# A change to a kernel

A Trainium2 kernel in raw Bass. Each change is traced through the code before it is run; then its result is given, and at the end why.

## The inputs

From the reference program:

~~~python
D_MODEL = 2048
BATCH = 1
SEQ = 512
DEPTH = 1
GRID_W = 64
CTX_LEN = 256
MLA_HEADS = 6
MLA_NOPE = 128
MLA_ROPE = 64
MLA_V = 128
MLA_Q_LORA = 512
MLA_KV_LORA = 256
ML_HEADS = 4
ML_DH = 192
ML_CHUNK = 64
ML_CONV = 3
NA_HEADS = 4
NA_DH = 128
NA_KR = 8
NA_KC = 16
D_FF = 256 * ((8 * D_MODEL // 3 + 255) // 256)
FFN_CONV = 3
ROPE_BASE = 10000.0
EPS = 1e-6
Q_BLOCK = 128
N_MOD = 6
MLA_W = MLA_HEADS * MLA_V
ML_W = ML_HEADS * ML_DH
NA_W = NA_HEADS * NA_DH
D_MIX = MLA_W + ML_W + NA_W
IN_SIZES = (MLA_Q_LORA, MLA_KV_LORA, MLA_ROPE, ML_W, ML_W, ML_W, ML_W, 2 * ML_HEADS, 2 * ML_HEADS, NA_W, NA_W, NA_W)
D_IN = sum(IN_SIZES)
IN_OFFSETS = tuple(sum(IN_SIZES[:i + 1]) for i in range(len(IN_SIZES) - 1))
kernel_name = 'hybrid_mla_mlstm_natten_convffn_dit'
_drawn_inputs = setup_inputs
def setup_inputs(seed: int = 0) -> dict:
    key = jax.random.key(seed)
    ks = jax.random.split(key, 25)
    f32 = jnp.float32
    L = DEPTH
    def nrm(i, shape, scale):
        return jax.random.normal(ks[i], shape, f32) * scale
    return {
        'x': nrm(0, (BATCH, SEQ, D_MODEL), 1.0),
        'c': nrm(1, (BATCH, D_MODEL), 1.0),
        'ctx': nrm(2, (BATCH, CTX_LEN, D_MODEL), 1.0),
        'c_ctx': nrm(3, (D_MODEL,), 1.0),
        'ada_w': nrm(4, (L, D_MODEL, N_MOD * D_MODEL), 0.5 * D_MODEL ** -0.5),
        'ada_b': nrm(5, (L, N_MOD * D_MODEL), 0.02),
        'norm1_g': 1.0 + nrm(6, (L, D_MODEL), 0.02),
        'norm2_g': 1.0 + nrm(7, (L, D_MODEL), 0.02),
        'w_in': nrm(8, (L, D_MODEL, D_IN), D_MODEL ** -0.5),
        'mla_q_norm': 1.0 + nrm(9, (L, MLA_Q_LORA), 0.02),
        'mla_kv_norm': 1.0 + nrm(10, (L, MLA_KV_LORA), 0.02),
        'mla_w_uq': nrm(11, (L, MLA_Q_LORA, MLA_HEADS * (MLA_NOPE + MLA_ROPE)), MLA_Q_LORA ** -0.5),
        'mla_w_uk': nrm(12, (L, MLA_KV_LORA, MLA_HEADS * MLA_NOPE), MLA_KV_LORA ** -0.5),
        'mla_w_uv': nrm(13, (L, MLA_KV_LORA, MLA_HEADS * MLA_V), MLA_KV_LORA ** -0.5),
        'ml_conv_w': nrm(14, (L, ML_CONV, 2 * ML_W), ML_CONV ** -0.5),
        'ml_conv_b': nrm(15, (L, 2 * ML_W), 0.02),
        'ml_i_bias': nrm(16, (L, 2, ML_HEADS), 0.1),
        'ml_f_bias': jnp.linspace(3.0, 6.0, ML_HEADS, dtype=f32) + nrm(17, (L, 2, ML_HEADS), 0.1),
        'na_rpb': nrm(18, (L, NA_HEADS, 2 * NA_KR - 1, 2 * NA_KC - 1), 0.1),
        'w_out': nrm(19, (L, D_MIX, D_MODEL), D_MIX ** -0.5),
        'ffn_w_up': nrm(20, (L, D_MODEL, 2 * D_FF), D_MODEL ** -0.5),
        'ffn_conv_w': nrm(21, (L, FFN_CONV, 2 * D_FF), FFN_CONV ** -0.5),
        'ffn_conv_b': nrm(22, (L, 2 * D_FF), 0.02),
        'ffn_w_down': nrm(23, (L, D_FF, D_MODEL), D_FF ** -0.5),
        'final_norm_g': 1.0 + nrm(24, (D_MODEL,), 0.02),
    }
def setup_inputs(seed=0):
    import zlib
    import numpy as np
    out = dict(_drawn_inputs(seed))
    spreads = {}
    factors = {'ctx': 3.367,
     'ada_b': 2.983,
     'norm1_g': 8.0,
     'norm2_g': 8.0,
     'mla_q_norm': 8.0,
     'mla_kv_norm': 8.0,
     'mla_w_uq': 3.843,
     'mla_w_uk': 4.146,
     'ml_conv_w': 2.955,
     'ml_conv_b': 64.0,
     'ml_i_bias': 28.896,
     'na_rpb': 8.0,
     'ffn_conv_b': 8.0,
     'final_norm_g': 8.212}
    for name, (base, spread) in spreads.items():
        noise = np.random.default_rng([zlib.crc32(name.encode()), seed]).standard_normal(out[name].shape)
        drawn = base * np.exp(spread * noise) if base else spread * noise
        out[name] = __import__('jax').numpy.asarray(drawn.astype(out[name].dtype))
    for name, factor in factors.items():
        out[name] = (out[name] * factor).astype(out[name].dtype)
    return out
~~~

## The kernel

This version passes the check below. Parts that the changes do not touch are left out, as marked.

~~~python
from contextlib import ExitStack
import concourse.bass as bass
from concourse import mybir
F32 = mybir.dt.float32
F32R = mybir.dt.float32r
ACT = mybir.ActivationFunctionType
ALU = mybir.AluOpType
AX_X = mybir.AxisListType.X
P = 128
DM, SEQ, CTX = 2048, 512, 256
TOK = SEQ + CTX
KT = DM // P
GRID_W = 64
ROWS = SEQ // GRID_W
MLA_H, NOPE, ROPE, MLA_V, Q_LORA, KV_LORA = 6, 128, 64, 128, 512, 256
ML_H, ML_D = 4, 192
ML_W = ML_H * ML_D
HALF = ML_D // 2
NA_H, NA_D, NA_KR, NA_KC = 4, 128, 8, 16
# ... lines 20 to 23 left out
GT = FT // GROUPS
# ... lines 25 to 29 left out
QT = SEQ // P
KEYT = TOK // P
RPB_W = 128
RPB_C0 = GRID_W - 1 - (NA_KC - 1)
NA_QC, NA_WC = GRID_W // QT, 2 * NA_KC
NA_LOC = ROWS * NA_WC
NA_KEYS = NA_LOC + CTX
# ... lines 37 to 88 left out
def build_program(nc, A, out):
    outer = ExitStack()
    with outer:
        def sb(name, shape, dt=F32, ctx=outer):
            return ctx.enter_context(nc.sbuf_tensor(name, shape, dt))
        def ps(name, shape, ctx):
            return ctx.enter_context(nc.psum_tensor(name, shape, F32))
        def sem(name):
            return outer.enter_context(nc.semaphore(name))
# ... lines 98 to 115 left out
                   w_ld=sem("a_weights_loaded"), q_ld=sem("a_q_loaded"), k_ld=sem("a_kv_loaded"), qg_ok=sem("a_q_g_done"),
                   sq_ok=sem("a_square_done"), qs_ok=sem("a_q_square_summed"))
        x_both = ground.at("x_both", [P, 2, KT, SEQ], T_X, F32R)
        early = dict(x_both=x_both, x_hi=x_both[:, 0, :, :], x_lo=x_both[:, 1, :, :],
                     x_raw=ground.at("x_under_low", [P, KT, SEQ], T_X + 32768),
                     raw=ground.at("f_raw0", [P, KT, P], T_W0), w_hi=ground.at("f_hi0", [P, KT, P], T_W0 + 8192, F32R),
                     w_lo=ground.at("f_lo0", [P, KT, P], T_W0 + 16384, F32R),
                     w_ld=sem("f_w_loaded0"), hi_ok=sem("f_hi_done"), lo_ok=sem("f_lo_done"),
                     mh_ok=sem("o_mix_hi_done"), ml_ok=sem("o_mix_lo_done"))
        front = ExitStack()
        spent = []
        def front_sem(name):
            spent.append(front.enter_context(nc.semaphore(name)))
            return spent[-1]
        ends = stage_front(nc, A, sb, ps, front_sem, sem, proj, vtok, ones, eps, mod, bias_ada, g1col, g2col, gfcol, sc_ffn, lat)
        stage_mix(nc, A, sb, ps, sem, proj, vtok, mix, ones, eps, front, spent, ends, lat, early)
        stage_tail(nc, A, out, ground, ps, sem, ones, eps, mod, sc_ffn, gfcol, early)
def stage_front(nc, A, sb, ps, sem, pool_sem, proj, vtok, ones, eps, mod, bias_ada, g1col, g2col, gfcol, sc_ffn, lat):
# ... lines 134 to 139 left out
    with ExitStack() as ctx:
        start = nc.sbuf_base
        hn = sb("hn", [P, 2, KT, TOK], F32R, ctx)
# ... lines 143 to 145 left out
        ring = sb("i_ring", [P, RING, HB * 2 * P], F32, ctx)
        raw = [sb(f"i_raw{s}", [P, KT, P], F32, ctx) for s in range(2)]
        w_hi = [sb(f"i_hi{s}", [P, KT, P], F32R, ctx) for s in range(2)]
        w_lo = [sb(f"i_lo{s}", [P, KT, P], F32R, ctx) for s in range(2)]
        both_sums = nc.alloc_sbuf_tensor_at("n_sums", [P, 2, TOK], F32, offset=nc.sbuf_base - 2 * KT * P * 4)
        st = [sb(f"i_stage{s}", [P, TOK], F32, ctx) for s in range(2)]
        vs = sb("i_vals", [P, KEYT, P], F32, ctx)
# ... lines 153 to 159 left out
        pt = [ps(f"i_ps{s}", [P, 1024], ctx) for s in range(2)]
# ... lines 161 to 197 left out
        lo_ok = sem("i_lo_done")
# ... lines 199 to 218 left out
        PAIRS = REST // 2
        MID = (NB - NFB) // 2
        slot_free, done, last = [], [0, 0], [None, None]
# ... lines 222 to 229 left out
        with nc.Block() as block:
            def load(sp, u, s):
                if positive(u - 1):
                    sp.wait_ge(lo_ok, u - 1)
# ... lines 234 to 266 left out
            def _(pool):
# ... lines 268 to 275 left out
                pool.dma_start(ident2[:, :], A["ident"]).then_inc(c_ld, 16)
# ... lines 277 to 294 left out
            def split_hi(act, u, s, i):
# ... lines 296 to 298 left out
                nc.scalar.activation(w_hi[s][:, :, :], raw[s][:, :, :], ACT.Copy).then_inc(hi_ok, 1)
# ... lines 300 to 306 left out
            def context_low(act, u):
                if width_of(u) == TOK:
# ... lines 309 to 311 left out
                    nc.scalar.activation(st[slot][:, SEQ:TOK], pt[s][:, TOK:1024], ACT.Copy).then_inc(low_ok, 1)
# ... lines 313 to 352 left out
            def first_out(act, e, n):
# ... lines 354 to 360 left out
                if n < 2:
                    nc.scalar.activation(t[:, :], pt[n][:, 0:TOK], ACT.Copy).then_inc(ev_ok, 1)
                elif n < NFB:
                    nc.scalar.activation(t[:, 0:SEQ], px[:, n - 2, :], ACT.Copy).then_inc(half_ok, 1)
                    nc.scalar.activation(t[:, SEQ:TOK], pt[n - 2][:, TOK:1024], ACT.Copy).then_inc(ev_ok, 1)
# ... lines 366 to 445 left out
            def split_lo(dve, u, s):
# ... lines 447 to 449 left out
                nc.vector.tensor_tensor(w_lo[s][:, :, :], raw[s][:, :, :], w_hi[s][:, :, :].bitcast(F32),
                                        ALU.subtract).then_inc(lo_ok, 1)
# ... lines 452 to 462 left out
            def _(dve):
# ... lines 464 to 517 left out
                def context(u):
                    if width_of(u) == TOK:
                        s, slot = u % 2, (u + NF) % 2
                        dve.wait_ge(low_ok, u + 1)
                        nc.vector.tensor_tensor(pt[s][:, SEQ:TOK], pt[s][:, SEQ:TOK], st[slot][:, SEQ:TOK], ALU.add).then_inc(ctx_ok, 1)
# ... lines 523 to 573 left out
            def product(pe, i, s, both):
                u = 2 * i + s
                pe.wait_ge(lo_ok, u + 1)
                if isinstance(u, int) and u < 2:
                    pe.wait_ge(ev_ok, 2 * (u + 1))
                else:
                    pe.wait_ge(ps_ok[s], i)
                trio = ((w_hi, hn_hi), (w_hi, hn_lo), (w_lo, hn_hi))
                if not both:
                    for k in range(KT):
                        for n, (w, x) in enumerate(trio):
                            mm = nc.tensor.matmul(pt[s][:, 0:SEQ], w[s][:, k, :], x[:, k, 0:SEQ], start=(k == 0 and n == 0),
                                                  stop=(k == KT - 1 and n == 2))
                else:
                    halves = pt[s][:, SEQ:1024].rearrange("p (a t) -> p a t", a=2)
                    for k in range(KT):
                        for n, (w, x) in enumerate(trio):
                            nc.tensor.matmul(pt[s][:, 0:SEQ], w[s][:, k, :], x[:, k, 0:SEQ], start=(k == 0 and n == 0),
                                             stop=(k == KT - 1 and n == 2))
                            if n == 0:
                                nc.tensor.matmul(halves, w[s][:, k, :], hn[:, :, k, SEQ:TOK], start=(k == 0), stop=False,
                                                 skip_group_check=True)
                    for k in range(KT):
                        mm = nc.tensor.matmul(pt[s][:, SEQ:TOK], w_lo[s][:, k, :], hn_hi[:, k, SEQ:TOK], start=False,
                                              stop=(k == KT - 1), skip_group_check=True)
                mm.then_inc(mm_ok, 1)
# ... lines 600 to 639 left out
            def _(pe):
# ... lines 641 to 692 left out
                def ada_rows(r):
# ... lines 694 to 697 left out
                    for n in range(2):
                        for g in range(4):
                            a = r * 1024 + n * 512
                            mm = nc.tensor.matmul(px[32 * g:32 * g + 32, n, :], ones[:, 0:32], acc[g][:, a:a + 512],
                                                  start=True, stop=True, skip_group_check=True)
# ... lines 703 to 712 left out
                product(pe, KT + 1, 0, False)
                ada_turn(0)
                ada_rows(1)
                product(pe, KT + 1, 1, False)
                ada_turn(1)
                product(pe, KT + 2, 0, False)
                product(pe, KT + 2, 1, False)
    return ends
SM_AT = 58368
ML_AT = 99840
RING_AT = ML_AT + 81920
WORK_AT = 47360
# ... lines 725 to 731 stand in the diff
    rrow = nc.dram_tensor("rrow", [2 * ML_H, KEYT, SEQ], F32, kind="Internal").ap()
    with ExitStack() as ctx:
        ident = sb("m_ident", [P, P], F32, ctx)
        ccol = sb("l_ccol", [P, KEYT + QT, 36], F32, ctx)
        rqs = sb("a_q_scale", [P, QT], F32, ctx)
        whole = sb("m_arena", [P, ARENA // 4], F32, ctx)
        arena = Arena(nc, nc.sbuf_base - ARENA, ARENA)
        ml = dict(q=arena.at("l_q", [HALF, 2 * ML_H, SEQ], ML_AT + 40960),
                  k=arena.at("l_k", [HALF, 2 * ML_H, TOK], ML_AT),
                  og=arena.at("l_o", [HALF, 2 * ML_H, SEQ], ML_AT + 24576),
                  v=arena.at("l_v", [P, KEYT, ML_H, ML_D + 1], ML_AT + 57344),
# ... lines 743 to 745 left out
        na = dict(q=arena.at("n_q", [P, NA_H, SEQ], 0), k=arena.at("n_k", [P, NA_H, TOK], 8192),
                  slab=arena.at("n_slab", [P, NA_H, 3, ROWS, NA_WC], 20480),
                  ext=arena.at("n_slab_wide", [P, NA_ROWS, NA_EXT], 32768),
                  win=arena.at("n_window", [P, 3, NA_WC], 43520),
                  vw=arena.at("n_v_windows", [P, QT, 2, NA_W], NSM_AT + 28928),
                  vc=arena.at("n_v_context", [P, CTX // P, NA_W], NSM_AT + 45312))
        rows_st = sem("l_rows_stored")
        mla = stage_mla(nc, A, arena, ps, sem, proj, ones, eps, ident, rqs, rows_st, front, spent, ends, ml, lat)
        stage_heads(nc, A, arena, ps, sem, proj, vtok, mix, ident, ones, rqs, rows_st, mla, ml, na, early)
def stage_mla(nc, A, arena, ps, sem, proj, ones, eps, ident, rqs, rows_st, front, spent, ends, ml, lat):
# ... lines 756 to 818 left out
    with ExitStack() as c2:
# ... lines 820 to 822 left out
        with nc.Block() as block:
            @block.sync
            def _(sp):
# ... lines 826 to 838 left out
                sp.dma_start(ident[:, :], A["ident"]).then_inc(r_ld, 16)
# ... lines 840 to 924 left out
            def _(dve):
# ... lines 926 to 1006 left out
                for st in range(KEYT):
                    early = st + T0 if st < QT else st - QT
                    nc.vector.tensor_tensor(
                        R[0:4, st, :].rearrange("r (t c) -> r t c", c=P), B[0:4, CTX:TOK].rearrange("r (t c) -> r t c", c=P),
                        base[0:4, T0:KEYT, early:early + 1].to_broadcast([4, QT, P]), ALU.add).then_inc(r_ok, 1)
# ... lines 1012 to 1015 left out
            def _(pe):
                for j, (kind, n) in enumerate(JOBS):
# ... lines 1018 to 1036 left out
                    for k in range(QK if kind[0] == "q" else KK):
# ... lines 1038 to 1042 left out
                        elif kind == "qr":
                            mm = nc.tensor.matmul(pj[j % 2][:, 0:SEQ], wr[:, k, 2 * n:2 * n + 2, :].rearrange("p a b -> p (a b)"),
                                                  qg[:, k, :], start=(k == 0), stop=(k == QK - 1))
                        elif kind == "kn":
# ... lines 1047 to 1056 left out
                    if (kind, n) == ("v", KEYT - 3):
                        pe.wait_ge(c_ok, 4)
                        for st in range(KEYT):
                            mm = nc.tensor.transpose(c_ps[:, st * 36:(st + 1) * 36], cnat[:, st * P:(st + 1) * P],
                                                     ident[0:36, 0:36])
                        pe.wait_ge(em_ok, 2)
                        for t in range(QT):
                            mm = nc.tensor.transpose(c_ps[:, (KEYT + t) * 36:(KEYT + t + 1) * 36], emr[:, t * P:(t + 1) * P],
                                                     ident[0:36, 0:36])
                        mm.then_inc(ct, 1)
        front.close()
    return q_n, q_s, k_n, k_rh, k_rl, v, qs_ld, kl_ok
def stage_heads(nc, A, arena, ps, sem, proj, vtok, mix, ident, ones, rqs, rows_st, mla, ml, na, early):
    with ExitStack() as ctx:
        banks = ps("m_banks", [P, 8, SEQ], ctx)
        def bank(a, n=1):
            return banks[:, a:a + n, :].rearrange("p a t -> p (a t)")
        q_n, q_s, k_n, k_rh, k_rl, v, qs_ld, kl_ok = mla
        def mla_score(mm, s, h, t):
            at = slice(t * P, (t + 1) * P)
            for a, b in ((0, SEQ), (SEQ, TOK)):
                mm(s[:, a:b], q_n[:, h, at], k_n[:, h, a:b], start=True, stop=False)
                mm(s[:, a:b], q_s[:, h, at], k_rh[:, a:b], start=False, stop=False)
                last = mm(s[:, a:b], q_s[:, h, at], k_rl[:, a:b], start=False, stop=True)
            return last
        x_hi, x_lo, x_raw = early["x_hi"], early["x_lo"], early["x_raw"]
        w_hi, w_lo, w_raw = early["w_hi"], early["w_lo"], early["raw"]
        ml_ld = sem("l_operands_loaded")
        og_ld = ml["og_ld"] = sem("l_output_gates_loaded")
        na_ld = sem("n2_loaded")
        nv_ld = sem("n2_values_loaded")
        nb_ld = sem("n2_bias_loaded")
        bb = sem("n2_bias_masked")
        mix_ld = [sem(f"o_mix_loaded{n}") for n in range(2)]
# ... lines 1091 to 1097 stand in the diff
        def from_block(ap):
            return ap.rearrange("p (b r c) -> p r b c", r=ROWS, b=QT)
        with nc.Block() as block:
            @block.sync
            def _(sp):
# ... lines 1103 to 1109 left out
                sp.dma_start(ml["causal"][:, :, :], A["causal"]).then_inc(two.c_ld, 16)
                for n in range(SLOTS_R):
                    two.load_rows(sp, n)
# ... lines 1113 to 1116 left out
                parts = [(na["q"][:, :, :], proj[row_of(O_NQ):row_of(O_NQ) + NA_W, 0:SEQ].rearrange("(a p) t -> p a t", p=P), na_ld)]
                parts += [(na["k"][:, 2 * n:2 * n + 2, :], proj[row_of(O_NK) + 2 * n * P:row_of(O_NK) + (2 * n + 2) * P, :].rearrange(
                    "(a p) t -> p a t", p=P), na_ld) for n in range(2)]
                parts.append((na["win"][:, :, :], A["window"], nb_ld))
# ... lines 1121 to 1131 left out
                sp.wait_ge(two.s_ok, two.UNITS)
                sp.wait_ge(two.hg_ok, 2 * (ML_H - 2))
                for b in range(QT):
                    for i in range(4):
                        src = bass.AP(vtok.tensor, (GRID_W * i + NA_FROM[b]) * V_COLS + ML_W,
                                      [[V_COLS, NA_WC], [4 * GRID_W * V_COLS, 2], [1, NA_W]])
                        sp.dma_start(na["vw"][NA_WC * i:NA_WC * (i + 1), b, :, :], src).then_inc(nv_ld, 16)
                sp.dma_start(na["vc"][:, :, :], vtok[SEQ:TOK, ML_W:V_COLS].rearrange("(k p) c -> p k c", p=P)).then_inc(nv_ld, 16)
                two.put(sp, ML_H - 2, mix)
                sp.wait_ge(two.v_ok, two.UNITS)
# ... lines 1142 to 1146 left out
                two.put(sp, ML_H - 1, mix)
                sp.dma_start(w_raw[:, :, :], A["w_out"][0:1, :, :, :].rearrange("o p k m -> (o p) k m")).then_inc(early["w_ld"], 16)
                sp.wait_ge(two.stored, 16 * ML_H)
                sp.dma_start(x_raw[:, half:LOADED, :], rows[:, half:LOADED, :]).then_inc(mix_ld[1], 16)
            @block.tensor
            def _(pe):
                def to_mlstm(u):
                    if u == 0:
                        pe.wait_ge(ml_ld, 16 * (2 + KEYT))
                        pe.wait_ge(one.e_ok, one.UNITS)
                    two.score(pe, u)
# ... lines 1158 to 1161 left out
                two.tensor(pe)
                def after(u):
                    if u == 2:
                        two.turn(pe, ML_H - 1)
                def ready(u):
                    if u == 0:
# ... lines 1168 to 1174 stand in the diff
                two.vector(dve)
                dve.wait_ge(bb, 3 * NA_H)
                def after(u):
                    two.finish(dve, u)
                    if u == 11:
                        dve.wait_ge(early["hi_ok"], 1)
# ... lines 1181 to 1187 stand in the diff
                def head_low(h):
                    nc.vector.tensor_tensor(by_block(x_lo[:, LOADED + h, :]), from_block(bank(2)),
                                            by_block(x_hi[:, LOADED + h, :].bitcast(F32)), ALU.subtract).then_inc(three.ol_ok, 1)
                three.vector(dve, after, head_low)
            @block.gpsimd
            def _(pool):
# ... lines 1194 to 1196 left out
                def slab():
                    pool.wait_ge(nb_ld, 16 * (ROWS + 1))
                    for a in range(NA_H):
                        for n in range(3):
                            nc.gpsimd.tensor_tensor(na["slab"][:, a, n, :, :], na["ext"][:, 2 * ROWS * a:2 * ROWS * a + ROWS, 8 * n:8 * n + NA_WC],
                                                    na["win"][:, n:n + 1, :].to_broadcast([P, ROWS, NA_WC]),
                                                    ALU.add).then_inc(bb, 1)
                two.gpsimd(pool, slab)
                three.gpsimd(pool)
            @block.scalar
            def _(act):
                def head_out(h):
                    if h >= 2:
                        act.wait_ge(one.stored[h % 2], 16 * (h // 2))
                    nc.scalar.activation(one.o[h % 2][:, :], bank(6 + h % 2), ACT.Copy).then_inc(one.oe_ok, 1)
# ... lines 1212 to 1219 left out
                def head_high(h):
                    if h == 0:
                        act.wait_ge(two.hg_ok, 2 * ML_H)
                    nc.scalar.activation(by_block(x_hi[:, LOADED + h, :]), from_block(bank(2)), ACT.Copy
                                         ).then_inc(three.oe_ok, 1)
                def after(u):
                    if u == 10:
                        act.wait_ge(early["w_ld"], 16)
                        nc.scalar.activation(w_hi[:, :, :], w_raw[:, :, :], ACT.Copy).then_inc(early["hi_ok"], 1)
                    if u >= 11:
                        for k in range(3 * (u - 11), min(3 * (u - 11) + 3, LOADED)):
# ... lines 1231 to 1234 left out
                            nc.scalar.activation(x_hi[:, k, :], x_raw[:, k, :], ACT.Copy).then_inc(early["mh_ok"], 1)
# ... lines 1236 to 1238 left out
def softmax(nc, arena, at, sem, tag, heads, score, v, scale, ident, lag, s_ps, t_ps, o_ps):
    D = P
    UNITS = heads * QT
    pr = [arena.at(f"{tag}_prob{n}", [P, TOK], at + 3072 * n) for n in range(lag)]
    at += 3072 * lag
    pn = [arena.at(f"{tag}_normed{n}", [P, TOK], at + 3072 * n) for n in range(lag)]
# ... lines 1245 to 1250 left out
    f.UNITS = UNITS
# ... lines 1252 to 1255 left out
    e_ok = f.e_ok = sem(f"{tag}_exp_done")
# ... lines 1257 to 1264 left out
    def tensor(pe, drain):
        SHARE = ((0, 1), (2,), (3, 4), (5,))
        def values(h, ks):
            if ks[0] == 0:
                pe.wait_ge(ta_ok, QT * (h + 1))
                pe.wait_ge(tv_ok, QT * (h + 1))
                if h >= 2:
                    pe.wait_ge(oe_ok, h - 1)
            for k in ks:
                mm = nc.tensor.matmul(o_ps[h % 2], v[:, k, h * D:(h + 1) * D], pT[h % 2][:, k, :],
                                      start=(k == 0), stop=(k == KEYT - 1))
            if ks[-1] == KEYT - 1:
                mm.then_inc(o_ok, 1)
        for u in range(UNITS + lag):
            if u < UNITS:
                if u >= 2:
                    pe.wait_ge(e_ok, u - 1)
                score(nc.tensor.matmul, s_ps[u % 2], u // QT, u % QT).then_inc(s_ok, 1)
            else:
                drain(u - UNITS)
            if u >= lag:
                w = u - lag
                pe.wait_ge(n_ok, w + 1)
                if w >= 1:
                    pe.wait_ge(ta_ok, w)
                    pe.wait_ge(tv_ok, w)
                for k in range(KEYT):
                    mm = nc.tensor.transpose(t_ps[:, k * P:(k + 1) * P], pn[w % lag][:, k * P:(k + 1) * P], ident[:, :])
                mm.then_inc(t_ok, 1)
                if w >= QT:
                    values(w // QT - 1, SHARE[w % QT])
        values(heads - 1, tuple(range(KEYT)))
    def vector(dve):
# ... lines 1298 to 1304 left out
        def inverse(u):
            dve.wait_ge(e_ok, u + 1)
# ... lines 1307 to 1318 left out
    def gpsimd(pool):
        for u in range(UNITS):
# ... lines 1321 to 1323 left out
            nc.gpsimd.tensor_scalar(pn[u % lag][:, :], pr[u % lag][:, :], rinv[:, u:u + 1], None, ALU.mult).then_inc(n_ok, 1)
    def scalar(act, head_out, drain):
# ... lines 1326 to 1339 left out
        for u in range(UNITS + lag):
            if u < UNITS:
# ... lines 1342 to 1344 left out
                nc.scalar.activation(pr[u % lag][:, :], s_ps[u % 2][:, 0:TOK], ACT.Exp, bias=nm[:, u:u + 1], scale=scale(u % QT),
                                     accum_out=rsum[:, u:u + 1]).then_inc(e_ok, 1)
            else:
                drain(u - UNITS)
# ... lines 1349 to 1354 left out
def windows(nc, arena, at, sem, na, ident, s_ps, t_ps, o_ps):
    D, LAG = P, 3
    UNITS = NA_H * QT
    KT_N = NA_KEYS // P
    LOC_T = NA_LOC // P
    pr = [arena.at(f"c_prob{n}", [P, NA_KEYS], at + 2048 * n) for n in range(LAG)]
    pn = [arena.at(f"c_normed{n}", [P, NA_KEYS], at + 6144 + 2048 * n) for n in range(LAG)]
    pT = [arena.at(f"c_probT{n}", [P, KT_N, SEQ], at + 12288 + 8192 * n) for n in range(2)]
    nm, rsum, rinv = (arena.at(f"c_{n}", [P, UNITS], at + 28672 + 64 * i) for i, n in enumerate(("negmax", "sum", "inv")))
    q, k, vw, vc, slab = na["q"], na["k"], na["vw"], na["vc"], na["slab"]
    f = Engines()
# ... lines 1366 to 1372 stand in the diff
    ta_ok = sem("c_turned_read_act")
    tv_ok = sem("c_turned_read_dve")
# ... lines 1375 to 1381 stand in the diff
                pe.wait_ge(e_ok, u - len(s_ps) + 1)
            ready(u)
            s = s_ps[u % len(s_ps)]
            mine = q[:, h, b * P:(b + 1) * P]
            near = k[:, h, 0:SEQ].rearrange("p (r c) -> p r c", c=GRID_W)[:, :, NA_FROM[b]:NA_FROM[b] + NA_WC]
            nc.tensor.matmul(s[:, 0:NA_LOC].rearrange("p (r c) -> p r c", c=NA_WC), mine, near, start=True, stop=True)
            nc.tensor.matmul(s[:, NA_LOC:NA_KEYS], mine, k[:, h, SEQ:TOK], start=True, stop=True).then_inc(s_ok, 1)
        def turn(w):
# ... lines 1390 to 1393 left out
            for n in range(KT_N):
                mm = nc.tensor.transpose(t_ps[w % 2][n // LOC_T][:, n % LOC_T * P:(n % LOC_T + 1) * P],
                                         pn[w % LAG][:, n * P:(n + 1) * P], ident[:, :])
            mm.then_inc(t_ok, 1)
        def values(h):
# ... lines 1399 to 1403 left out
            for n in range(LOC_T, KT_N):
                nc.tensor.matmul(o, vc[:, n - LOC_T, at], p[:, n, :], start=(n == LOC_T), stop=False, skip_group_check=True)
            for b in range(QT):
                mine = slice(b * P, (b + 1) * P)
                for n in range(LOC_T):
                    mm = nc.tensor.matmul(o[:, mine], vw[:, b, n, at], p[:, n, mine], start=False, stop=(n == LOC_T - 1),
                                          skip_group_check=True)
            mm.then_inc(o_ok, 1)
        for u in range(UNITS + LAG):
            if u < UNITS:
                score(u)
                after(u)
# ... lines 1416 to 1426 stand in the diff
            h, b = w // QT, w % QT
            dve.wait_ge(t_ok, w + 1)
            if h >= 2:
                dve.wait_ge(o_ok, h - 1)
            nc.vector.tensor_copy(pT[h % 2][:, LOC_T:KT_N, b * P:(b + 1) * P],
# ... lines 1432 to 1435 left out
        for u in range(UNITS + LAG):
            if u < UNITS:
# ... lines 1438 to 1443 left out
                after(u)
            if 1 <= u <= UNITS:
                dve.wait_ge(e_ok, u)
                nc.vector.reciprocal(rinv[:, u - 1:u], rsum[:, u - 1:u]).then_inc(r_ok, 1)
            if u >= LAG:
                w = u - LAG
# ... lines 1450 to 1453 left out
    def gpsimd(pool):
        for u in range(UNITS):
            pool.wait_ge(r_ok, u + 1)
            if u >= LAG:
                pool.wait_ge(t_ok, u - LAG + 1)
            nc.gpsimd.tensor_scalar(pn[u % LAG][:, :], pr[u % LAG][:, :], rinv[:, u:u + 1], None, ALU.mult).then_inc(n_ok, 1)
    def scalar(act, head_high, after):
# ... lines 1461 to 1470 left out
        for u in range(UNITS + LAG):
# ... lines 1472 to 1476 left out
            if u < UNITS:
                act.wait_ge(nm_ok, u + 1)
                if u >= LAG:
                    act.wait_ge(n_ok, u - LAG + 1)
                nc.scalar.activation(pr[u % LAG][:, :], s_ps[u % len(s_ps)][:, 0:NA_KEYS], ACT.Exp, bias=nm[:, u:u + 1], scale=1.0,
                                     accum_out=rsum[:, u:u + 1]).then_inc(e_ok, 1)
# ... lines 1483 to 1486 left out
def mlstm(nc, arena, sem, ml, banks, ident):
    ORDER = ORDER_R
    UNITS = ML_H * KEYT
# ... lines 1490 to 1513 left out
    f.UNITS = UNITS
# ... lines 1515 to 1526 left out
    hg_ok = f.hg_ok = sem("g_head_gated")
# ... lines 1528 to 1539 left out
    def put(sp, h, mix):
        sp.wait_ge(hg_ok, 2 * (h + 1))
# ... lines 1542 to 1602 left out
    def gated(dve, h):
# ... lines 1604 to 1607 left out
        for a in range(2):
            dve.wait_ge(tu_ok, 2 * h + a + 1)
            nc.vector.tensor_tensor(ho[h % 2][:, a, :], b_ps[a], og[:, 2 * h + a, :], ALU.mult).then_inc(hg_ok, 1)
# ... lines 1611 to 1649 left out
    def turn(pe, h):
        pe.wait_ge(hs_ok, QT * (h + 1))
        for a in range(2):
            if h >= 1:
                pe.wait_ge(hg_ok, 2 * (h - 1) + a + 1)
            for t in range(QT):
                mm = nc.tensor.transpose(b_ps[a][:, t * P:(t + 1) * P], hs[h % 2][:, t, a * HALF:(a + 1) * HALF], ident[:, :])
            mm.then_inc(tu_ok, 1)
    def tensor(pe):
        def values(n):
            h, i = n // KEYT, n % KEYT
            st, s = ORDER[i], n % SLOTS
            pe.wait_ge(a_ok, products_done(n))
            for d in (1, 0):
                for t, at in blocks(st, d):
                    if i == 0 and h >= 1 and t % 2 == 0:
                        pe.wait_ge(pt_ok if d else hs_ok, QT * (h - 1) + t + 2)
                    mm = nc.tensor.matmul(acc(d, t), ring[s][:, at * P:(at + 1) * P], v[:, st, h, :], start=(i == 0 and t % 2 == 0),
                                          stop=(i == KEYT - 1), skip_group_check=True)
            mm.then_inc(v_ok, 1)
        for n in range(UNITS):
            if n + 2 < UNITS:
                score(pe, n + 2)
            if n == 0:
                pe.wait_ge(z_ok, 1)
            values(n)
            if n >= KEYT and n % KEYT == 1:
                turn(pe, n // KEYT - 1)
    f.load_rows, f.put, f.weights, f.finish = load_rows, put, weights, finish
    f.score, f.turn = score, turn
    f.tensor, f.vector, f.gpsimd, f.scalar = tensor, vector, gpsimd, scalar
    return f
def stage_tail(nc, A, out, ground, ps, sem, ones, eps, mod, sc_ffn, gfcol, early):
    PLAIN = 4
    PAIRS = FT - PLAIN
    HK = KT // 2
    D0 = KT + 2 * PLAIN
    ud = nc.dram_tensor("u_spill", [FT, P, SEQ], F32, kind="Internal").ap()
    hd = nc.dram_tensor("h_spill", [P, KT, SEQ], F32, kind="Internal").ap()
    with ExitStack() as ctx:
        conv = ground.at("f_conv", [P, 2 * FT, 4], 0)
        warm = ground.at("f_root_warm", [P, 1], 1408)
        cw = [ground.at(f"f_c{n}", [P, 2, SEQ], at) for n, at in enumerate((1536, 9728))]
        c = [t[:, 0, :] for t in cw]
        y = [ground.at("f_gate", [P, SEQ], 5632), ground.at("f_val", [P, SEQ], 7680)]
        u_full = [ground.at(f"f_u{n}", [P, SEQ], at) for n, at in enumerate((208512, 13824))]
# ... lines 1696 to 1699 left out
        raw = [early["raw"], ground.at("f_raw1", [P, KT, P], 73344)]
        w_hi = [early["w_hi"], ground.at("f_hi1", [P, KT, P], 81536, F32R)]
        w_lo = [early["w_lo"], ground.at("f_lo1", [P, KT, P], 89728, F32R)]
# ... lines 1703 to 1705 left out
        t4 = [ground.at(f"f_t4_{n}", [P, w, SEQ // 2], at) for n, (w, at) in enumerate(((2, 11776), (2, 9728), (4, 134784)))]
        x_both = early["x_both"]
# ... lines 1708 to 1710 left out
        x_hi, x_lo, x_raw = early["x_hi"], early["x_lo"], early["x_raw"]
# ... lines 1712 to 1718 left out
            return ground.at(f"f_u_{name}{b}_{j}", [P, 2, SEQ // 2], 97920 + 4096 * j + skip, kind)[:, :, :]
        u_hi, u_lo, u_raw = ([[u_tile(name, tiles, b, j) for j in range(GT)] for b in range(2)]
                             for name, tiles in (("hi", x_hi), ("lo", x_lo), ("raw", x_raw)))
        ssum = c[0]
        shd = ground.at("f_shift_step", [P, HK], 1440)
        shn = ground.at("f_shift_negative", [P, HK], 1472)
        rstd = ssum[:, :]
        sq = [y[0][:, :], y[1][:, :]]
        pt = [ps(f"f_ps{s}", [P, SEQ], ctx) for s in range(2)]
        pb = [ps(f"f_late_ps{s}", [P, SEQ], ctx) for s in range(2)]
        pf = [ps(f"f_first_ps{s}", [P, SEQ], ctx) for s in range(2)]
        pn = [ps(f"f_pn{n}", [P, SEQ], ctx) for n in range(2)]
        x_ld = [sem(f"o_x_loaded{n}") for n in range(2)]
        mh_ok, ml_ok = early["mh_ok"], early["ml_ok"]
        conv_ld = sem("f_conv_loaded")
        sq_ok = sem("f_square_done")
        acc = sem("f_sum_step")
        ss_ok = sem("f_sum_ready")
        rt = sem("f_root_done")
        rs = sem("f_rstd_done")
# ... lines 1739 to 1741 left out
        w_ld = [early["w_ld"], sem("f_w_loaded1")]
        hi_ok, lo_ok = early["hi_ok"], early["lo_ok"]
# ... lines 1744 to 1779 left out
        EARLY, LATE = slice(0, HALF_T), slice(HALF_T, SEQ)
# ... lines 1781 to 1784 left out
        bank = [[pt[0], pt[1], pb[0]], [pb[1], pf[0], pf[1]]]
# ... lines 1786 to 1825 left out
        with nc.Block() as block:
            def load(sp, t, s, src, kt):
                if positive(t - 1):
                    sp.wait_ge(lo_ok, t - 1)
                sp.dma_start(raw[s][:, 0:kt, :], src.rearrange("o p k m -> (o p) k m")).then_inc(w_ld[s], 16)
            @block.sync
            def _(sp):
# ... lines 1833 to 1868 left out
                sp.wait_ge(lo_ok, D0)
# ... lines 1870 to 1885 left out
                last = PAIRS - 1
                sp.wait_ge(bl_ok, split_by(last - 1, 6))
# ... lines 1888 to 1892 left out
                sp.wait_ge(pq_ok, 7 * last + 3)
# ... lines 1894 to 1909 left out
            def _(pool):
# ... lines 1911 to 1934 left out
                last = PAIRS - 1
                kept(GT)
                pool.wait_ge(pq_ok, 7 * last + 1)
                get_u(0, 0, 4, u_first[0])
                pool.wait_ge(pq_ok, 7 * last + 4)
                get_u(0, 4, 8, u_first[1])
                pool.wait_ge(pq_ok, 7 * last + 6)
# ... lines 1942 to 1949 left out
            def split_hi(act, t, s, i, kt):
# ... lines 1951 to 1953 left out
                nc.scalar.activation(w_hi[s][:, 0:kt, :], raw[s][:, 0:kt, :], ACT.Copy).then_inc(hi_ok, 1)
# ... lines 1955 to 1968 left out
            def block_high(act, i, q, par, r):
# ... lines 1970 to 1983 left out
                nc.scalar.activation(slot_of(w_hi, q), source(par, q), ACT.Copy).then_inc(bh_ok, 1)
            def part_copy(act, i, q, par):
# ... lines 1986 to 1989 left out
                nc.scalar.activation(cw[to][:, :, at], bank[par][frm][:, :].rearrange("p (a t) -> p a t", a=2), ACT.Copy).then_inc(ra_ok, 1)
# ... lines 1991 to 2025 left out
            def high(act, n):
                k, at, f = item(n)
                act.wait_ge(xn, n + 1)
                nc.scalar.activation(x_hi[:, k, at], f, ACT.Identity, bias=mod[:, 3 * KT + k, 0:1]).then_inc(hh, 1)
# ... lines 2030 to 2037 left out
            def _(act):
# ... lines 2039 to 2068 left out
                nc.scalar.activation(w_hi[0][:, :, :], raw[0][:, :, :], ACT.Copy).then_inc(hi_ok, 1)
                act.wait_ge(mm_ok, F0)
                for n in range(KT, 2 * KT):
                    high(act, n)
                    if n == KT + HK:
                        act.wait_ge(w_ld[1], 16 * (KT // 2 + 2))
                        nc.scalar.activation(w_hi[1][:, :, :], raw[1][:, :, :], ACT.Copy).then_inc(hi_ok, 1)
# ... lines 2076 to 2123 left out
                def closing(i, par, r):
                    last = isinstance(i, int) and i == PAIRS - 1
# ... lines 2126 to 2177 left out
            def split_lo(dve, t, s, kt):
# ... lines 2179 to 2181 left out
                nc.vector.tensor_tensor(w_lo[s][:, 0:kt, :], raw[s][:, 0:kt, :], w_hi[s][:, 0:kt, :].bitcast(F32),
                                        ALU.subtract).then_inc(lo_ok, 1)
            def split_lo_into(dve, t, to, frm, high):
                dve.wait_ge(hi_ok, t)
                nc.vector.tensor_tensor(to[:, :, :], frm[:, :, :], high[:, :, :].bitcast(F32), ALU.subtract).then_inc(lo_ok, 1)
            def outer(dve, n, s):
# ... lines 2188 to 2214 left out
            def form_sum(dve, q, k):
                base, late, early, upper = h[:, k, LATE], h[:, HK + k, LATE], h[:, k, EARLY], h[:, HK + k, EARLY]
                if q == 1:
                    nc.vector.tensor_tensor(base, early, base, ALU.subtract).then_inc(ts_ok, 1)
# ... lines 2219 to 2221 left out
                elif q == 4:
                    dve.wait_ge(ts_ok, summed_by(2, k))
                    nc.vector.scalar_tensor_tensor(early, late, -1.0, early, ALU.mult, ALU.subtract).then_inc(ts_ok, 1)
# ... lines 2225 to 2227 left out
            def block_sum(dve, i, q, par, r):
                a11, a12, both = (block_of(par, n) for n in range(3))
                three = S_buf[2][:, :, :]
                if q == 2:
# ... lines 2232 to 2234 left out
                    nc.vector.tensor_tensor(three, a11, both, ALU.add).then_inc(bs_ok, 1)
                else:
                    dve.wait_ge(bs_ok, sum_by(i, 2))
                    dve.wait_ge(bl_ok, split_by(i, 1))
                    nc.vector.tensor_tensor(both, a12, three, ALU.add).then_inc(bs_ok, 1)
            def block_low(dve, i, q, par):
                dve.wait_ge(bh_ok, split_by(i, q))
                nc.vector.tensor_tensor(slot_of(w_lo, q), source(par, q), slot_of(w_hi, q).bitcast(F32), ALU.subtract).then_inc(bl_ok, 1)
# ... lines 2243 to 2289 left out
            def _(dve):
                for k in range(LOW_EARLY, LOADED):
                    dve.wait_ge(mh_ok, k + 1)
                    nc.vector.tensor_tensor(x_lo[:, k, :], x_raw[:, k, :], x_hi[:, k, :].bitcast(F32),
                                            ALU.subtract).then_inc(ml_ok, 1)
# ... lines 2295 to 2312 left out
                def first_low(s):
                    dve.wait_ge(hi_ok, F0 + 1 + s)
                    nc.vector.tensor_tensor(first_lo[s][:, :, :], raw[s][:, :, :], first_hi[s][:, :, :].bitcast(F32),
                                            ALU.subtract).then_inc(lo_ok, 1)
# ... lines 2317 to 2330 left out
                def low(n):
                    k, at, f = item(n)
                    dve.wait_ge(hh, n + 1)
                    nc.vector.scalar_tensor_tensor(x_lo[:, k, at], f, mod[:, 3 * KT + k, 0:1],
                                                   x_hi[:, k, at].bitcast(F32), ALU.add, ALU.subtract).then_inc(hl, 1)
# ... lines 2336 to 2403 left out
                def closing(i, par, r):
                    last = isinstance(i, int) and i == PAIRS - 1
# ... lines 2406 to 2488 left out
            def product(pe, t, s, ks, v_hi, v_lo, first=False, free=None, tiles=None, loaded=None, pieces=False):
                pe.wait_ge(lo_ok, t + 1)
                if free:
                    pe.wait_ge(*free)
                elif positive(t - 1):
                    pe.wait_ge(ev_ok, t - 1)
                a, b = tiles or (w_hi[s], w_lo[s])
                to = pt[s][:, :].rearrange("p (a t) -> p a t", a=2) if pieces else pt[s][:, :]
                for k in ks:
                    if first and k < LOADED:
                        pe.wait_ge(ml_ok, k + 1)
                    if loaded and k in loaded:
# ... lines 2501 to 2507 stand in the diff
                pe.wait_ge(hi_ok, t + 1)
                pe.wait_ge(*free)
                for k in ks:
                    for n, v in enumerate((v_hi, v_lo)):
                        nc.tensor.matmul(pt[0][:, :], w_hi[0][:, k, :], v(k, at), start=(k == 0 and n == 0), stop=False)
                pe.wait_ge(lo_ok, t + 1)
                for k in ks:
                    mm = nc.tensor.matmul(pt[0][:, :], w_lo[0][:, k, :], v_hi(k, at), start=False, stop=(k == len(ks) - 1))
                mm.then_inc(mm_ok, 1)
            def half_products(pe, t, ks, v_hi, v_lo, sums):
                def one(s, at, to, done, mid=None):
                    for k in ks:
                        if mid and k == SUM_AT:
                            mid()
                        for n, (w, v) in enumerate(((w_hi, v_hi), (w_hi, v_lo), (w_lo, v_hi))):
                            mm = nc.tensor.matmul(to[s][:, 0:HALF_T], w[s][:, k, :], v(k, at), start=(k == 0 and n == 0),
                                                  stop=(k == len(ks) - 1 and n == 2))
                    mm.then_inc(done, 1)
                for s in range(2):
                    pe.wait_ge(lo_ok, t + s + 1)
                    pe.wait_ge(ev_ok, t + s - 1)
                    one(s, EARLY, pt, half_ok)
                one(0, LATE, pb, mm_ok, sums)
                one(1, LATE, pb, mm_ok)
            def part(pe, i, q, par):
                first = isinstance(i, int) and i == 0
# ... lines 2534 to 2568 left out
            def sum_half(pe, n, at, summed):
                pe.wait_ge(acc, summed)
                nc.tensor.matmul(pn[(n - 1) % 2][:, 0:HALF_T], ones[:, :], ssum[:, at], start=True, stop=True).then_inc(ss_ok, 1)
            def first_pair(pe):
                for n in range(2 * KT):
# ... lines 2574 to 2577 left out
                    for s in range(2):
                        if n == 0:
                            pe.wait_ge(lo_ok, F0 + 1 + s)
                        for m, (w, v) in enumerate(((first_hi, x_hi), (first_hi, x_lo), (first_lo, x_hi))):
                            mm = nc.tensor.matmul(pf[s][:, at], w[s][:, k, :], v[:, k, at], start=(k == 0 and m == 0),
                                                  stop=(k == KT - 1 and m == 2))
                        if n == 2 * KT - 1:
                            mm.then_inc(mm_ok, 1)
            @block.tensor
            def _(pe):
                every = range(KT)
                def in_hi(k, at):
# ... lines 2590 to 2596 stand in the diff
                    product(pe, 2 * i + 1, 1, every, in_hi, in_lo)
                half_products(pe, KT - 2, every, in_hi, in_lo, lambda: sum_half(pe, 1, EARLY, KT + 1))
                first_pair(pe)
                product_low_last(pe, F0 + 2, every, in_hi, in_lo, (read_ok, 1))
                product(pe, F0 + 3, 1, every, in_hi, in_lo, free=(read_ok, 2))
                for n in range(2, PLAIN):
                    for s in range(2):
                        product(pe, F0 + 2 * n + s, s, every, in_hi, in_lo)
# ... lines 2605 to 2610 left out
                ks = range(GT)
                for g in range(GROUPS):
# ... lines 2613 to 2619 left out
                    if g == 0:
                        product(pe, t, 0, ks, hidden_hi, hidden_lo, free=(ev_ok, D0), tiles=(down_hi, down_lo),
# ... lines 2622 to 2670 left out
def constants():
# ... lines 2672 to 2680 left out
    for b, n in enumerate(NA_KIND):
        first = np.clip(np.arange(NA_QC) + b * NA_QC - NA_KC // 2, 0, GRID_W - NA_KC)[:, None]
# ... lines 2683 to 2705 left out
~~~

## The check

Each version is built for the chip and then run in the instruction-level simulator with its race detector on. The run must end, and the outputs must be finite and agree with the reference within bounds. A version can fail by a data race, a semaphore race, a deadlock, NaN or inf, wrong values, a read of memory that it has not written, or a refusal by the build. The simulator fills memory that was never written with NaN and refuses most reads of bytes that still belong to an earlier tile.

## Change 1, to the kernel above

~~~diff
--- before.py
+++ after.py
@@ -725,7 +725,8 @@
 ARENA = 203776
 NSM_AT = 80128
 LOADED = (MLA_H * MLA_V + ML_W) // P
-LOW_EARLY = 6
+LOW_EARLY = 8
+STARTED = 7
 SLOTS_R = 5
 ORDER_R = (4, 5, 0, 1, 2, 3)
 def stage_mix(nc, A, sb, ps, sem, proj, vtok, mix, ones, eps, front, spent, ends, lat, early):
@@ -1091,7 +1092,7 @@
         one = softmax(nc, arena, SM_AT, sem, "a", MLA_H, mla_score, v, lambda t: rqs[:, t:t + 1], ident, 2,
                       [bank(0, 2), bank(2, 2)], bank(4, 2), [bank(6), bank(7)])
         two = mlstm(nc, arena, sem, ml, banks, ident)
-        three = windows(nc, arena, NSM_AT, sem, na, ident, [bank(0), bank(1), bank(3)],
+        three = windows(nc, arena, NSM_AT, sem, na, ident, [bank(1), bank(0), bank(3)],
                         [(bank(4), bank(5)), (bank(6), bank(7))], bank(2))
         def by_block(ap):
             return ap.rearrange("p (r b c) -> p r b c", r=ROWS, b=QT)
@@ -1168,7 +1169,25 @@
                         pe.wait_ge(na_ld, 16 * 3)
                     if u == 2:
                         pe.wait_ge(two.hs_ok, QT * ML_H)
-                three.tensor(pe, after, ready, lambda: pe.wait_ge(two.hg_ok, 2 * ML_H), lambda: pe.wait_ge(nv_ld, 16 * (4 * QT + 1)))
+                def begun(a, b):
+                    if a == 0:
+                        pe.wait_ge(early["lo_ok"], 1)
+                        pe.wait_ge(three.e_ok, NA_H * QT - 2)
+                    for k in range(a, b):
+                        pe.wait_ge(early["ml_ok"], k + 1)
+                        for n, (m, v) in enumerate(((w_hi, x_hi), (w_hi, x_lo), (w_lo, x_hi))):
+                            nc.tensor.matmul(bank(0), m[:, k, :], v[:, k, :], start=(k == 0 and n == 0), stop=False,
+                                             skip_group_check=True)
+                def between(w):
+                    last = NA_H * QT - 1
+                    if w == last - 3:
+                        begun(0, 3)
+                    elif w == last:
+                        begun(3, 4)
+                    elif w == last + 1:
+                        begun(4, STARTED)
+                three.tensor(pe, after, ready, lambda: pe.wait_ge(two.hg_ok, 2 * ML_H), lambda: pe.wait_ge(nv_ld, 16 * (4 * QT + 1)),
+                             between)
             @block.vector
             def _(dve):
                 one.vector(dve)
@@ -1181,7 +1200,7 @@
                         nc.vector.tensor_tensor(w_lo[:, :, :], w_raw[:, :, :], w_hi[:, :, :].bitcast(F32),
                                                 ALU.subtract).then_inc(early["lo_ok"], 1)
                     if u >= 12:
-                        for k in range(2 * (u - 12), min(2 * (u - 12) + 2, LOW_EARLY)):
+                        for k in range(2 * (u - 12), 2 * (u - 12) + 2):
                             dve.wait_ge(early["mh_ok"], k + 1)
                             nc.vector.tensor_tensor(x_lo[:, k, :], x_raw[:, k, :], x_hi[:, k, :].bitcast(F32),
                                                     ALU.subtract).then_inc(early["ml_ok"], 1)
@@ -1366,7 +1385,7 @@
     s_ok = sem("c_scored")
     b_ok = sem("c_biased")
     nm_ok = sem("c_negmax_done")
-    e_ok = sem("c_exp_done")
+    e_ok = f.e_ok = sem("c_exp_done")
     r_ok = sem("c_inv_done")
     n_ok = sem("c_normed")
     t_ok = sem("c_turned")
@@ -1375,7 +1394,7 @@
     o_ok = sem("c_head_done")
     oe_ok = f.oe_ok = sem("c_head_read")
     ol_ok = f.ol_ok = sem("c_head_low")
-    def tensor(pe, after, ready, turnable, values_loaded):
+    def tensor(pe, after, ready, turnable, values_loaded, between):
         def score(u):
             h, b = u // QT, u % QT
             if u >= len(s_ps):
@@ -1416,11 +1435,13 @@
             if u >= LAG:
                 if u - LAG == 1:
                     turnable()
+                between(u - LAG)
                 turn(u - LAG)
                 if (u - LAG) % QT == 0 and u - LAG >= QT:
                     if u - LAG == QT:
                         values_loaded()
                     values((u - LAG) // QT - 1)
+        between(UNITS)
         values(NA_H - 1)
     def vector(dve, after, head_low):
         def turned(w):
@@ -2501,7 +2522,7 @@
                         pe.wait_ge(*loaded[k])
                     for n, (m, v) in enumerate(((a, v_hi), (a, v_lo), (b, v_hi))):
                         mm = nc.tensor.matmul(to, m[:, k, :], v(k, slice(0, SEQ)), start=(k == 0 and n == 0),
-                                              stop=(k == len(ks) - 1 and n == 2))
+                                              stop=(k == KT - 1 if first else k == len(ks) - 1) and n == 2, skip_group_check=first)
                 mm.then_inc(mm_ok, 1)
             def product_low_last(pe, t, ks, v_hi, v_lo, free):
                 at = slice(0, SEQ)
@@ -2590,7 +2611,7 @@
                     return x_hi[:, k, at]
                 def in_lo(k, at):
                     return x_lo[:, k, at]
-                product(pe, 0, 0, every, in_hi, in_lo, True)
+                product(pe, 0, 0, range(STARTED, KT), in_hi, in_lo, True)
                 product(pe, 1, 1, every, in_hi, in_lo)
                 with pe.Fori(1, KT // 2 - 1) as i:
                     product(pe, 2 * i, 0, every, in_hi, in_lo)
~~~

### Trace

1. The hunks, in order.
- `LOW_EARLY` goes from 6 to 8, and `STARTED = 7` is new.
- The `windows` score banks become `[bank(1), bank(0), bank(3)]`.
- New `begun` and `between` on the tensor queue multiply `w_hi/w_lo` with `x_hi/x_lo` into `bank(0)`, waiting on `lo_ok`, `three.e_ok` and `ml_ok`.
- The vector loop loses its `min(..., LOW_EARLY)`.
- `f.e_ok` is exported, `tensor` takes `between`, and calls are added before each `turn` and before the last `values`.
- Tail `product` gets a new `stop` and `skip_group_check=first`. Product 0 runs over `range(STARTED, KT)`.

2. Constants. `LOADED = (768 + 768) / 128 = 12`, KT = 16, QT = 4, NA_H = 4, so `windows` has 16 units with LAG 3. The low split without `min`: u=12 gives k=0,1; u=13 gives 2,3; u=14 gives 4,5; u=15 gives 6,7. That is eight tiles, equal to the new `LOW_EARLY`. The tail loop `range(LOW_EARLY, LOADED)` then does 8..11. `ml_ok` reaches 12 in tile order, and each wait `k + 1` keeps its meaning.

3. Are tiles 6 and 7 split before they are there? `x_raw` is `T_X + 32768`. One half of `x_both` is 16*512*4 = 32768 bytes, so `x_lo[k]` lies on `x_raw[k]` and the subtract is in place. It waits `mh_ok >= k + 1`. The scalar queue copies 0-2 at u=11, 3-5 at u=12, 6-8 at u=13, so `mh_ok` 8 comes from its `after(13)`. The copy has read `x_raw[k]` before the overwrite, and the wait orders the two.

4. Can that new wait close a circle? The vector queue at u=15 waits for scalar `after(13)`, whose second load needs `two.stored` at 16*ML_H. That store needs `hg_ok` 8. The tensor queue already demands `hg_ok >= 8` at `turnable()`, w=1, so the gating is long past by u=15. The load itself is on the sync queue, behind nothing that depends on u=15 among the printed lines. No circle is seen.

5. The bank swap. Unit u uses `s_ps[u % 3]`: 0 is bank 1, 1 is bank 0, 2 is bank 3. Could bank 1 be unfree at unit 0, where bank 0 used to stand? Before the change unit 1 wrote bank 1 after only `ready(0)` and `after(0)`; the only wait visible there is `na_ld`, ahead of unit 0, and `ready(1)` adds none. Units 0 and 1 thus share the same set of tensor-queue waits concerning the mLSTM's use of PSUM, and exchanging them loses no order. Bank 3 keeps its `hs_ok` wait at u=2. Readers follow `s_ok`.

6. Is bank 0 free for `begun(0, 3)`? `last = 15`, so it runs at w=12, which is loop u=15, after `score(15)`. Unit 13 is the last on bank 0 (13 % 3 = 1); 14 goes to bank 3 and 15 to bank 1. The wait is `three.e_ok >= 14`, so the exponentials of units 0..13 are complete. The exponential of unit 13 itself waited `nm_ok >= 14`, so the vector reads and writes of bank 0 precede it. Later tensor work uses banks 4-7 for turns and bank 2 for values. The Trainium skill's PSUM page says two engines on one bank and quadrant collide; here no second engine is left on bank 0.

7. Operands of `begun`. `lo_ok >= 1` comes from the vector split of `w_lo` at u=11, which waits `hi_ok` 1, so `w_hi` is covered too. `ml_ok >= k + 1` covers `x_lo[k]` and, through `mh_ok`, `x_hi[k]`. All are F32R tiles in SBUF, the same types that `product` passes. Tiles 12..15, written by `head_high` and `head_low`, are not touched.

8. Does `begun` block the queue that feeds its own waits? At w=12 it needs `ml_ok` 3, done by vector `after(13)`: score 13, `mh_ok` 4 from scalar `after(12)`, and turns up to 9 for vector work before it. The tensor queue has issued score 15 and turn 11. `e_ok` 14 needs `n_ok` 11, gpsimd unit 10, which needs `t_ok` 8. That is available.
At w=15, `begun(3, 4)` needs `ml_ok` 4, which also comes from `after(13)`. `between(16)` runs `begun(4, 7)`, needing `ml_ok` 7 from vector `after(15)`; that call stands before the vector's `turned(12)`, whose turn is already issued. All sixteen turns are issued by then. The scalar lines 1472-1476 and 1483-1486 are left out; a turn numbered u-3 or lower is available in each case. No deadlock follows.

9. Which bits does the partial sum leave? `begun` sets `start` only at k=0, n=0, clearing the bank, and continues with `stop=False`. By the skill's PSUM page a matmul without the first flag adds where the bits are set, and the last flag has no effect. k runs 0-2, 3, 4-6: seven tiles, 21 matmuls. Product 0 runs k=7..15 with `start` false always. Together each tile occurs exactly once.

10. Is `pt[0]` the same bank? `banks` in `stage_heads` is [P, 8, SEQ], 512*4 = 2048 bytes each, hence all eight banks. No other PSUM tensor can therefore be live, and its `ctx` closes before the tail. There `pt[0]` is the first PSUM allocation printed, one full bank, followed by seven others. With allocation from the bottom `f_ps0` is bank 0 again. The allocator's choice is not printed; eight one-bank tensors in sequence fit that order. Lines between the two stages contain no tensor-queue write to bank 0, and product 0 is the first product of the tail.

11. Could the builder or simulator object to accumulation into a tensor with a new name? `skip_group_check` is true on both sides. The data and bits lie at the same physical bytes, written by the tensor engine itself, and the skill's PSUM page states that bits belong to physical PSUM and that MATMULs complete in order.

12. The new `stop`: first gives `k == 15 and n == 2`; otherwise `k == len(ks) - 1`, as before. `mm.then_inc(mm_ok, 1)` is still one per product. The waits `lo_ok >= 1` and `ml_ok` for k=7..11 remain; `begun` has covered the earlier tiles. Slot 0 reuse hangs on `mm_ok`, which follows `begun` on the same queue.

13. Forecast. Nothing printed leaves an access unordered or a tile missing or doubled. The riskiest new access is the accumulation carried through bank 0 into the tail; `e_ok >= 14`, together with the swap that makes unit 13 its last user, closes the front. The first-allocated `pt[0]` closes the end, apart from the unprinted allocator. A pass is expected.

Verdict before the run: it passes the check (chance of passing: 83 in 100).

### Result

The version read memory that it had not written, or went out of bounds.

~~~text
RuntimeError: Attempt to read data for psum tensor f_ps0 (id: 10) accessed memory that's potentially conflicting with
  - m_banks (line 95, 
~~~

## Trying a fix

The message says that a read of PSUM tensor `f_ps0` met bytes belonging to `m_banks`, the tensor of `stage_heads`; it is cut after `line 95`, the helper `ps`. The change's `begun` writes seven tiles' partial sum through `bank(0)`, a view of `m_banks`. `stage_heads` then closes that tensor and `stage_tail` allocates `f_ps0`. Product 0 over `range(STARTED, KT)` never sets `start`, since k begins at 7, so its first matmul has to add to, and hence read, bytes written under the earlier tensor. The same address is not enough. The repair has to keep one tensor alive from `begun` through the evacuation. `m_banks` fills all eight banks, so every tail bank must be a view of it; redirecting only product 0 would leave the readers on `f_ps0`.

~~~diff
--- before.py
+++ after.py
@@ -117,5 +117,5 @@
                    sq_ok=sem("a_square_done"), qs_ok=sem("a_q_square_summed"))
         x_both = ground.at("x_both", [P, 2, KT, SEQ], T_X, F32R)
-        early = dict(x_both=x_both, x_hi=x_both[:, 0, :, :], x_lo=x_both[:, 1, :, :],
+        early = dict(held=outer, x_both=x_both, x_hi=x_both[:, 0, :, :], x_lo=x_both[:, 1, :, :],
                      x_raw=ground.at("x_under_low", [P, KT, SEQ], T_X + 32768),
                      raw=ground.at("f_raw0", [P, KT, P], T_W0), w_hi=ground.at("f_hi0", [P, KT, P], T_W0 + 8192, F32R),
@@ -1070,5 +1070,5 @@
 def stage_heads(nc, A, arena, ps, sem, proj, vtok, mix, ident, ones, rqs, rows_st, mla, ml, na, early):
     with ExitStack() as ctx:
-        banks = ps("m_banks", [P, 8, SEQ], ctx)
+        banks = early["banks"] = ps("m_banks", [P, 8, SEQ], early["held"])
         def bank(a, n=1):
             return banks[:, a:a + n, :].rearrange("p a t -> p (a t)")
@@ -1746,8 +1746,8 @@
         rstd = ssum[:, :]
         sq = [y[0][:, :], y[1][:, :]]
-        pt = [ps(f"f_ps{s}", [P, SEQ], ctx) for s in range(2)]
-        pb = [ps(f"f_late_ps{s}", [P, SEQ], ctx) for s in range(2)]
-        pf = [ps(f"f_first_ps{s}", [P, SEQ], ctx) for s in range(2)]
-        pn = [ps(f"f_pn{n}", [P, SEQ], ctx) for n in range(2)]
+        pt = [early["banks"][:, s, :] for s in range(2)]
+        pb = [early["banks"][:, 2 + s, :] for s in range(2)]
+        pf = [early["banks"][:, 4 + s, :] for s in range(2)]
+        pn = [early["banks"][:, 6 + n, :] for n in range(2)]
         x_ld = [sem(f"o_x_loaded{n}") for n in range(2)]
         mh_ok, ml_ok = early["mh_ok"], early["ml_ok"]
~~~

Bank 0 now has one owner from `begun` to the tail's readers, so the accumulation and evacuation read bytes of their own tensor. The eight views use exactly the eight banks, and `m_banks` closes with `outer`, so no new PSUM space is needed. The printed uses slice two dimensions, which a view allows. Left-out lines might need a tensor object or another PSUM allocation, and the race detector may yet find a fault hidden by this refusal; a pass is likelier. Chance of passing: 83 in 100.

The patched version passed the check.

The pass confirms that one live `m_banks` from `begun` into the tail's readers removes the refusal, and that the left-out lines accept views; it was not run on a chip. The tail now names bank 0 instead of relying on where the allocator puts a new tensor. If the allocator had already put `f_ps0` on bank 0, as is likely but not printed, the patched matmuls write the same bytes in the same order as before, and the patch only quiets the check. It adds no wait and gives up no part of the change, only PSUM release between the stages. Only banks kept as views fit beside `m_banks`.

## Why change 1 failed

The check's own text decides: the simulator refuses most reads of bytes that still belong to an earlier tile, and a matmul that accumulates is such a read. Before the change `k` began at 0 in product 0, so its first matmul overwrote the bank under the tail's own tensor.

The Trainium skill's PSUM page ties data and bits to physical PSUM, so a chip would add correctly if the tail's first tensor lay on bank 0. That is likely, but its address is not printed.

The trace in hindsight. Step 11 went wrong. It asked whether "accumulation into a tensor with a new name" could be refused, and closed on "The data and bits lie at the same physical bytes". That is an argument about the chip; the text of the check answers for the simulator.

`skip_group_check` on both sides says nothing about which tensor owns the bytes. The place to look was the lifetime of each PSUM tensor, set by the `ctx` passed to `ps`, against the first use of product 0.

Step 10 settled only where `pt[0]` probably lies, and step 13 took that as enough when it wrote that "The first-allocated `pt[0]` closes the end"; even the right address does not carry ownership across. Steps 2 to 9 hold on the points that decide, and the patched version leaves their waits and counts unchanged.

To carry over. When a PSUM accumulation is begun in one tensor and continued with `start` false in another allocated later, treat the first continuing matmul as a read and check that the same tensor still owns those bytes, since equal addresses do not satisfy this simulator.
